# A change to a kernel

A Trainium2 kernel in raw Bass. Each change is traced through the code before it is run; then its result is given, and at the end why.

## The inputs

From the reference program:

~~~python
D_MODEL = 1024
BATCH = 1
SEQ = 512
DEPTH = 1
CTX_LEN = 256
GRID_W = 64
D_MIX = D_MODEL
HEAD_DIM = 64
ATT_HEADS = 8
ATT_KV_HEADS = 2
GQA_GROUP = ATT_HEADS // ATT_KV_HEADS
D_ATT = ATT_HEADS * HEAD_DIM
D_ATT_KV = ATT_KV_HEADS * HEAD_DIM
ATT_SCALE = HEAD_DIM ** -0.5
ROPE_THETA = 10000.0
ROPE_PAIRS = HEAD_DIM // 4
Q_BLOCK = 128
RWKV_HEADS = 8
RWKV_HEAD = 64
D_RWKV = RWKV_HEADS * RWKV_HEAD
D_DECAY_LORA = 64
D_AAA_LORA = 64
D_GATE_LORA = 128
D_RWKV_IN = 3 * D_RWKV + D_DECAY_LORA + D_AAA_LORA + D_GATE_LORA
D_IN = D_ATT + 2 * D_ATT_KV + D_RWKV_IN
ATT_CUTS = (D_ATT, D_ATT + D_ATT_KV, D_ATT + 2 * D_ATT_KV)
RWKV_CUTS = (D_RWKV, 2 * D_RWKV, 3 * D_RWKV, 3 * D_RWKV + D_DECAY_LORA,
             3 * D_RWKV + D_DECAY_LORA + D_AAA_LORA)
N_EXPERTS = 16
CAPACITY_FACTOR = 2
D_EXPERT = D_MODEL
N_MOD = 6
LN_EPS = 1e-5
RMS_EPS = 1e-6
GN_EPS = 64e-5
L2_EPS = 1e-12
ALPHA = (2.0 * DEPTH) ** 0.25
BETA = (8.0 * DEPTH) ** -0.25
DEPTH_2 = 2
N_HEADS_DIL = 6
def setup_inputs(seed=0):
    out = dict(first_inputs(seed))
    for name, value in second_inputs(seed + 1).items():
        if name != "x":
            out[name + "_2"] = value
    return out
def setup_inputs(seed=0):
    import zlib
    import numpy as np
    out = dict(_drawn_inputs(seed))
    spreads = {}
    factors = {'q_gain': 8.0,
     'k_gain': 8.0,
     'decay_up': 8.0,
     'lnx_g': 4.031,
     'lnx_b': 8.0,
     'diff_subln_gain_2': 4.851}
    for name, (base, spread) in spreads.items():
        noise = np.random.default_rng([zlib.crc32(name.encode()), seed]).standard_normal(out[name].shape)
        drawn = base * np.exp(spread * noise) if base else spread * noise
        out[name] = __import__('jax').numpy.asarray(drawn.astype(out[name].dtype))
    for name, factor in factors.items():
        out[name] = (out[name] * factor).astype(out[name].dtype)
    return out
~~~

## The kernel

This version passes the check below. Parts that the changes do not touch are left out, as marked.

~~~python
from contextlib import ExitStack
import math
import numpy as np
import concourse.bass as bass
from concourse import mybir
F32 = mybir.dt.float32
F32R = mybir.dt.float32r
ALU = mybir.AluOpType
ACT = mybir.ActivationFunctionType
AX = mybir.AxisListType
P = 128
D = 1024
KD = D // P
T, TC = 512, 256
NT, NTC = T // P, TC // P
NTA = NT + NTC
NALL = T + TC
# ... lines 18 to 22 left out
NF = FF // P
# ... lines 24 to 26 left out
SLOT = 4096
RING = 4
NEG = -1.0e30
def constants():
    t = np.arange(P)
    ident = np.eye(P, dtype=np.float32)
    cum = np.zeros((2, P, 258), np.float32)
# ... lines 34 to 36 left out
    first = (s <= mid) * 1.0
# ... lines 38 to 40 left out
    cum[0, :, 257] = 1.0 - first[:, 0]
    last = (s >= P - 1 - mid) * 1.0
    cum[1, :, 0:128] = (s >= q) * 1.0 - last
    cum[1, :, 128:256] = (s > q) * 1.0 - last
    cum[1, :, 256] = last[:, 0]
    cum[1, :, 257] = 1.0 - last[:, 0]
# ... lines 47 to 58 stand in the diff
    inv = (np.float32(10000.0) ** (-np.arange(16, dtype=np.float32) / np.float32(16))).astype(np.float32)
    ang = np.stack([pos // 64, pos % 64], -1).astype(np.float32)[:, :, None] * inv
    rope = np.stack([np.cos(ang), np.sin(ang)], 1).reshape(NT, P, 64).transpose(1, 0, 2).astype(np.float32)
    slots = np.tile(np.arange(1, CAP + 1, dtype=np.float32), (P, 1))
    x = np.arange(896)[None, :] - 384
    rel = t[:, None] - x
    mult = np.zeros(rel.shape)
# ... lines 66 to 80 left out
    def past(self, *key):
        lane, n = self.known.get(key, ("pe", 0))
        assert not self.final or key in self.known, key
        return self.sems[lane], n
class Lane:
    def __init__(self, name, engine, sem, marks):
        self.name, self.engine, self.sem, self.marks = name, engine, sem, marks
        self.wait_ge = engine.wait_ge
        self.n = 0
    def did(self, ins, *key):
        self.n += 1
        if key:
            self.marks.now[key] = (self.name, self.n)
    def name_last(self, *key):
        self.marks.now[key] = (self.name, self.n)
    def own(self):
        return self.sem, self.n
def build(nc, a, out, known, final, upto, debug):
    ctx = ExitStack()
    marks = Marks(known, final)
    with ctx:
# ... lines 102 to 117 left out
        banks = ctx.enter_context(nc.psum_tensor("banks", [P, 8, 512], F32))
        used = [0]
        def shaped(ap, shape):
            if len(shape) > 1:
                names = " ".join("abcde"[:len(shape)])
                ap = ap.rearrange(f"p ({names}) -> p {names}", **{k: v for k, v in zip("abcde", shape)})
            return ap
        def region(off, *shape):
            n = int(np.prod(shape))
            if off < RING_WORDS:
                assert off + n <= RING_WORDS, (off, shape)
                return shaped(ring[:, off:off + n], shape)
            assert off + n <= ARENA, (off, shape)
            return shaped(arena[:, off - RING_WORDS:off - RING_WORDS + n], shape)
# ... lines 132 to 135 left out
            def take(self, *shape):
                r = region(self.at, *shape)
                self.at += int(np.prod(shape))
                assert self.at <= self.end, ("arena", self.at, self.end)
                return r
# ... lines 141 to 152 left out
        past = marks.past
        V, S, TE, G = nc.vector, nc.scalar, nc.tensor, nc.gpsimd
        views = {"final_x": None}
        def program(l_):
# ... lines 157 to 198 left out
            def stage(name, fence=True, **fns):
                if me.name == "sp":
                    stages.append(name)
                    return
                fn = fns.get(me.name)
                if fn is not None:
                    if stages and fence:
                        for other in ("pe", "act", "dve", "pool"):
                            me.wait_ge(*past("end", stages[-1], other))
                    fn(me)
                me.name_last("end", name, me.name)
                stages.append(name)
# ... lines 211 to 226 left out
            def products(name, groups, act_extra=None, dve_extra=None, pool_fn=None, units=(), depth=2, fence=True, before=None, presplit=0):
# ... lines 228 to 280 left out
            def copy_out(dst, view=lambda b: b):
                def read(l, bank):
                    if l is act:
                        l.did(S.activation(dst, view(bank), ACT.Copy).then_inc(l.sem, 1))
                    else:
                        l.did(V.tensor_copy(dst, view(bank)).then_inc(l.sem, 1))
# ... lines 287 to 292 left out
            ident = keep.take(P)
# ... lines 294 to 548 left out
                    def read(l, bank, j=j, t0=t0, t1=t1, o=o):
                        if j >= 2 and t0 == 0:
                            l.wait_ge(*past("shifted", j - 2))
                        l.did(S.activation(pb[:, j % 2, t0 + o:t1 + o], bank[:, 0:t1 - t0], ACT.Copy).then_inc(l.sem, 1),
                              "projected", j, t0)
# ... lines 554 to 570 left out
            def attention(name, heads, width, score, val, dst, scale, bufs, bias=None, lam=None, need=(), diags=None):
# ... lines 572 to 593 left out
                def f_pe(l):
                    for k in need:
                        l.wait_ge(*smalls[k])
                    def turn(u):
                        i, h, t = units[u]
                        l.wait_ge(*past(name, "P", u))
                        for g in range((n_key[t] + 3) // 4):
# ... lines 601 to 603 left out
                            for j in range(4 * g, min(4 * g + 4, n_key[t])):
                                turned = banks[:, b, (j - 4 * g) * P:(j - 4 * g + 1) * P]
# ... lines 606 to 611 left out
                            l.did(ins.then_inc(l.sem, 1), name, "turned", u, g)
# ... lines 613 to 635 left out
                            l.did(ins.then_inc(l.sem, 1), name, "S", u)
# ... lines 637 to 640 left out
                def f_dve(l):
                    def finish(u):
# ... lines 643 to 648 left out
                        p1 = sb(u)[:, 0:w]
# ... lines 650 to 662 left out
                                                         op0=ALU.mult, op1=ALU.add).then_inc(l.sem, 1), name, "P", u)
                        else:
                            l.did(V.tensor_scalar(p1, p1, c[:, 4:5], None, ALU.mult).then_inc(l.sem, 1), name, "P", u)
# ... lines 666 to 697 left out
                                               ACT.Copy).then_inc(l.sem, 1), name, "T", u, g)
# ... lines 699 to 721 left out
            def part_two():
                hole = Stack(base.at, base.at + KD * NALL)
# ... lines 724 to 743 left out
                def qk_dve(l):
# ... lines 745 to 777 left out
                    for t in range(NT):
# ... lines 779 to 789 left out
                        l.did(V.tensor_tensor(t2, r3, r4, ALU.add).then_inc(l.sem, 1))
# ... lines 791 to 805 left out
                def qk_pool(l):
                    l.did(G.memset(pad2, 0.0).then_inc(l.sem, 1), "pad2_clear")
                    l.did(G.tensor_copy(wide2, sel[:, 0:1].to_broadcast([P, P])).then_inc(l.sem, 1), "wide2")
                stage("qk_norm", pe=qk_pe, dve=qk_dve, act=qk_act, pool=qk_pool)
                gs = []
                for k in range(4):
                    def read(l, bank, k=k):
                        for h in range(2):
                            hs = slice(64 * h, 64 * h + 64)
                            copy_out(qz[hs, 2 * k + h, :], lambda b, hs=hs: b[hs, :])(l, bank)
# ... lines 816 to 818 left out
                def zero_q(l):
                    for h in range(NH):
                        z = 64 - 64 * (h % 2)
                        l.did(G.memset(qz[z:z + 64, h, :], 0.0).then_inc(l.sem, 1))
# ... lines 823 to 837 left out
            def part_three():
                low = Stack(0, RING * SLOT)
                hole = Stack(base.at, base.at + KD * NALL)
                sft_at = base.at + KD * NALL + 64
                high = after_proj.branch()
                high.at -= NT * 768 + NTC * 256
# ... lines 844 to 856 stand in the diff
                both = lambda v: v.rearrange("p q (x c) -> p q x c", x=3)[:, :, 0::2, :]
                ytm = high.take(NT, 512)
# ... lines 859 to 880 stand in the diff
                kd, bb = pre.take(2, 4, P), pre.take(2, 4, P)
                E1, Em, E0 = pre.take(2, 4, P), pre.take(2, 4, P), pre.take(2, 4, P)
                order = [[4, 5, 0, 1, 2, 3], [5, 4, 3, 2, 1, 0]]
                small("rwkv", [(masks, a["k_gram"].rearrange("d p n -> p d n")),
                               (levm, a["k_lev"].rearrange("d p l n -> p d l n")),
                               (cum, a["k_cum"].rearrange("d p n -> p d n")),
# ... lines 887 to 904 left out
                def gates_pool(l):
                    l.did(G.memset(upd[64:128], 0.0).then_inc(l.sem, 1))
                    l.did(G.memset(upi[0:64], 0.0).then_inc(l.sem, 1))
                stage("rwkv_gates", act=gates, dve=gates_dve, pool=gates_pool)
                gs = []
                for j in range(4):
                    for t0, t1 in ((0, T), (T, NALL)):
                        def read(l, bank, j=j, t0=t0, t1=t1):
                            l.did(V.tensor_scalar(sq[:, j, t0:t1], bank[:, 0:t1 - t0], L2_EPS ** 2, None, ALU.max).then_inc(l.sem, 1),
                                  "kk_squares")
# ... lines 915 to 928 left out
                    l.did(S.activation(sq, sq, ACT.Exp, scale=-0.5).then_inc(l.sem, 1), "kk_over")
                def unit_kk(l):
                    l.wait_ge(*past("kk_over"))
                    l.did(V.tensor_tensor(kkn, kkn, sq, ALU.mult).then_inc(l.sem, 1))
# ... lines 933 to 941 stand in the diff
                    nm = f"rwkv{n}"
                    tok = [slice(order[d][n] * P, order[d][n] * P + P) for d in range(2)]
                    gs = []
                    for d in range(2):
                        def read(l, bank, d=d):
                            l.did(V.tensor_tensor(sw[:, d, :], bank, w0[:, d, :], ALU.add).then_inc(l.sem, 1), nm, "w", d)
                        def read_a(l, bank, d=d):
                            l.did(V.tensor_tensor(aa[:, d], four(bank), col4(26 + 4 * d), ALU.add).then_inc(l.sem, 1), nm, "a_in", d)
                        gs.append({"by": "dve", "read": read, "mms": acc(lambda b: b, [(sft[:, 12, tok[d]], upd[:, d, :])])})
                        gs.append({"by": "dve", "read": read_a, "mms": [
                            ("m", (lambda b, j=j: b[:, j * P:(j + 1) * P]), upi[:, d, j * P:(j + 1) * P], sft[:, 12, tok[d]],
                             True, True) for j in range(4)]})
                    def act_x(l):
                        for d in range(2):
                            l.wait_ge(*past(nm, "w", d))
# ... lines 957 to 966 stand in the diff
                            l.did(V.scalar_tensor_tensor(out=kd[:, d], in0=aa[:, d], scalar=-1.0, in1=col4(18), op0=ALU.add,
                                                         op1=ALU.mult).then_inc(l.sem, 1))
                            l.did(V.tensor_tensor(bb[:, d], kkn[:, :, tok[d]], aa[:, d], ALU.mult).then_inc(l.sem, 1))
# ... lines 970 to 976 stand in the diff
                            l.did(S.activation(E1[:, d], four(bank), ACT.Exp, scale=-DECAY_K).then_inc(l.sem, 1))
                            l.did(S.activation(Em[:, d], four(bank), ACT.Exp, scale=DECAY_K).then_inc(l.sem, 1))
                        def read0(l, bank, d=d):
                            l.did(S.activation(E0[:, d], four(bank), ACT.Exp, scale=-DECAY_K).then_inc(l.sem, 1), nm, "exps", d)
# ... lines 981 to 988 left out
                    def dve_y(l):
                        l.wait_ge(*l.own())
                        for d in range(2):
                            l.wait_ge(*past(nm, "exps", d))
                            qs = slice(4 * d, 4 * d + 4)
# ... lines 994 to 1108 stand in the diff
                    def seq_pe(l):
                        for d in range(2):
# ... lines 1111 to 1116 stand in the diff
                                for h in range(2):
# ... lines 1118 to 1130 stand in the diff
                            l.wait_ge(*past(sq_, "U", d))
                            c = order[d][n]
                            if n < NTA - 1:
                                for q in range(4 * d, 4 * d + 4):
                                    TE.matmul(banks[:, 4 + d, js(q)], BKt[:, q, 0, :], both(U_[:, d])[:, q % 4], start=True, stop=False)
                                    ins = TE.matmul(banks[:, 4 + d, js(q)], BKt[:, q, 1, :], both(vtm[:, c])[:, q % 4],
# ... lines 1137 to 1147 left out
                    def seq_act(l):
                        for d in range(2):
                            l.wait_ge(*past(sq_, "Wmade", d))
                            l.did(S.activation(both(W_[:, d]), of_bank(banks[:, d, :]), ACT.Copy).then_inc(l.sem, 1), sq_, "W", d)
                        for d in range(2):
                            l.wait_ge(*past(sq_, "Umade", d))
                            l.did(S.activation(both(U_[:, d]), of_bank(banks[:, 2 + d, :]), ACT.Copy).then_inc(l.sem, 1), sq_, "U", d)
                    def seq_dve(l):
# ... lines 1156 to 1165 left out
                        for d in range(2):
                            c = order[d][n]
                            if n < NTA - 1:
                                l.wait_ge(*past(sq_, "Smade", d))
                                own = sum_[:, d]
                                if n:
# ... lines 1172 to 1175 left out
                                    l.did(V.tensor_tensor(state[:, d], state[:, d], own, ALU.add).then_inc(l.sem, 1))
                                else:
                                    l.did(V.tensor_tensor(state[:, d], four(banks[:, 4 + d, :]), ones2.unsqueeze(1)
                                                          .to_broadcast([P, 4, P]), ALU.mult).then_inc(l.sem, 1))
                            if c < NT:
                                l.wait_ge(*past(sq_, "Ymade", d))
                                first = order[1 - d].index(c) > n
                                if first:
                                    l.did(V.tensor_copy(ytm[:, c, :], banks[:, 6 + d, :]).then_inc(l.sem, 1))
                                else:
                                    l.did(V.tensor_tensor(ytm[:, c, :], banks[:, 6 + d, :], ytm[:, c, :], ALU.add).then_inc(l.sem, 1))
# ... lines 1187 to 1204 left out
                small("lnx", [(lg, a["lnx_g"].to_broadcast([P, 512])), (lb, a["lnx_b"].to_broadcast([P, 512]))],
                      after="rwkv5seq")
# ... lines 1207 to 1209 left out
                def gn_dve(l):
# ... lines 1211 to 1226 left out
                    pairs = lambda ap: ap.rearrange("p (tq x) c -> p tq x c", x=2)
# ... lines 1228 to 1244 left out
            def part_four():
# ... lines 1246 to 1259 left out
                small("ln1", [(xr, a["x"][0].rearrange("(t p) n -> p t n", p=P)),
                              (g1, a["ln1_g"].to_broadcast([P, D])), (b1, a["ln1_b"].to_broadcast([P, D])),
                              (rw, a["router_w"][0].rearrange("(k p) e -> p k e", p=P)), (slots, a["k_slots"])],
                      after="rwkv5seq")
# ... lines 1264 to 1276 left out
                def out_pe(l):
# ... lines 1278 to 1288 left out
                    def turn(t):
                        l.wait_ge(*past(wt, "xh", t))
                        for hf in range(2):
                            for i in range(4):
                                k = 4 * hf + i
                                ins = TE.transpose(banks[:, 2 * t + hf, i * P:(i + 1) * P], xh[:, t, k * P:(k + 1) * P], ident)
                            l.did(ins.then_inc(l.sem, 1), wt, "turned", t, hf)
# ... lines 1296 to 1514 left out
                            l.did(ins.then_inc(l.sem, 1), ex, "turned", q, hf)
# ... lines 1516 to 1717 left out
                        l.did(ins.then_inc(l.sem, 1), name, "turned", t, hf)
# ... lines 1719 to 1766 left out
                        def add(t):
                            l.wait_ge(*past(name, "ysd", t))
                            l.did(V.reciprocal(ss[:, t:t + 1], ss[:, t:t + 1]).then_inc(l.sem, 1))
                            l.wait_ge(*l.own())
                            l.did(V.scalar_tensor_tensor(out=ytmp[:, t % 2, :], in0=ybank(t), scalar=ss[:, t:t + 1], in1=grow,
                                                         op0=ALU.mult, op1=ALU.mult).then_inc(l.sem, 1))
                            l.wait_ge(*l.own())
                            l.did(V.tensor_tensor(x[:, t, :], x[:, t, :], ytmp[:, t % 2, :], ALU.add).then_inc(l.sem, 1), name, "x", t)
# ... lines 1775 to 1844 left out
                            def first(l, bank, f=f):
                                l.did(S.activation(hid[:, f, :], bank, ACT.Sigmoid).then_inc(l.sem, 1), nm, "sig", f)
                            def read(l, bank, f=f):
                                l.wait_ge(*past(nm, "sig", f))
                                l.did(V.tensor_tensor(hid[:, f, :], bank, hid[:, f, :], ALU.mult).then_inc(l.sem, 1))
# ... lines 1850 to 1960 left out
                            def read(l, bank, i=i):
                                if 10 <= i < 13:
                                    if l is act:
                                        l.did(S.activation(qk[:, i, :], bank, ACT.Copy, scale=HD ** -0.5).then_inc(l.sem, 1))
                                    else:
                                        l.did(V.tensor_scalar(qk[:, i, :], bank, HD ** -0.5, None, ALU.mult).then_inc(l.sem, 1))
                                elif i < 3:
                                    for h in range(2):
                                        hs = slice(64 * h, 64 * h + 64)
                                        copy_out(qz_a(2 * i + h)[hs, :], lambda b, hs=hs: b[hs, :])(l, bank)
                                else:
                                    copy_out(qk[:, i, :])(l, bank)
# ... lines 1973 to 2223 left out
            if me.name == "sp":
# ... lines 2225 to 2231 left out
                for name in debug or ():
                    v = views[name]
                    shape = [v.shape[i] for i in range(len(v.shape))]
                    sends.append((nc.dram_tensor("dbg_" + name, shape, F32, kind="ExternalOutput").ap(), v))
# ... lines 2236 to 2279 left out
~~~

## The check

Each version is built for the chip and then run in the instruction-level simulator with its race detector on. The run must end, and the outputs must be finite and agree with the reference within bounds. A version can fail by a data race, a semaphore race, a deadlock, NaN or inf, wrong values, a read of memory that it has not written, or a refusal by the build. The simulator fills memory that was never written with NaN and refuses most reads of bytes that still belong to an earlier tile. The race detector takes semaphore waits and drains, with what follows from them, as order. Queue order serves between TensorE's matmuls and transposes, except in the row-tile case below; on another engine it does not order a compute instruction's write after an earlier compute instruction's read, whatever the distance. It also counts as data races, when nothing orders them, two engines on one PSUM bank and 32-partition quadrant, reads included; two matmuls from different row tiles of one tiling mode into one bank and quadrant; and two Pool instructions in which different Q7 cores both read or both write the same 16 partitions, the cores being counted from each operand's start partition. A wait on an engine's compute instruction covers its earlier compute instructions. Most reads of SBUF or PSUM bytes last written under another tensor's name are refused, padding included.

## Change 1, to the kernel above

~~~diff
--- before.py
+++ after.py
@@ -47,12 +47,14 @@
     strict = np.stack([(s < q), (s > q)]).astype(np.float32)
     incl = np.stack([(s <= q), (s >= q)]).astype(np.float32)
     gram = np.concatenate([strict, incl, strict, incl], -1)
-    lev = np.zeros((2, P, 7, P), np.float32)
-    for i in range(7):
+    lev = np.zeros((2, P, 5, 32), np.float32)
+    c = s % 32
+    k = np.arange(32)[None, :]
+    for i in range(5):
         n = 1 << i
-        same = (s // (2 * n)) == (q // (2 * n))
-        lev[0, :, i] = same & (s // n < q // n)
-        lev[1, :, i] = same & (s // n > q // n)
+        same = (c // (2 * n)) == (k // (2 * n))
+        lev[0, :, i] = same & (c // n > k // n)
+        lev[1, :, i] = same & (c // n < k // n)
     ones2 = np.kron(np.eye(2), np.ones((64, 64))).astype(np.float32)
     hsel = np.kron(np.eye(2), np.ones((64, 1))).astype(np.float32)
     pos = np.arange(T)
@@ -844,13 +846,15 @@
                 R, K_, V_ = 0, 4, 8
                 CELLS = 8
                 masks = low.take(2, 512)
-                levm = low.take(2, 7, P)
+                levm = low.take(2, 5, 32)
                 cum = low.take(2, 258)
                 ones2 = low.take(P)
                 hsel = low.take(2)
                 w0 = low.take(2, 512)
                 upd, upi = low.take(2, 512), low.take(2, 512)
-                low_cells = [low.take(512) for _ in range(3)]
+                Al = low.take(4, 16, 32)
+                Xp = low.take(16, 32)
+                XTp = low.take(16, 32)
                 big = low.branch()
                 vtm = hole.take(NTA, 4, 192)
                 window = lambda v, q, h: v[:, q % 4, 64 * h:64 * h + 128]
@@ -859,22 +863,22 @@
                 bonus = high.take(NT, 8)
                 kkn = high.take(4, NALL)
                 RA = high.take(CELLS, 256)
-                XT = high.take(CELLS, 2, 256)
+                XTf = high.take(16, P)
+                BK = high.take(CELLS, 2, P)
                 ends = high.take(2, 8)
                 end_old = high.take(2, 4)
                 hop = high.take(2, 4)
                 vdead = Stack(sft_at + V_ * NALL, sft_at + 12 * NALL)
                 BKt = vdead.take(CELLS, 2, P)
                 state = vdead.take(2, 4, P)
-                Am = region(RING * SLOT + 2 * P + 4 * T, CELLS, 2, P)
+                Amf = region(RING * SLOT + 2 * P + 4 * T, 2, 8, P)
                 U_ = region(RING * SLOT + 2 * P + 4 * T, 2, 4, 192)
-                cells_from = hole.at
-                W_ = region(cells_from, 2, 4, 192)
+                W_ = shaped(Al.rearrange("p a b c -> p (a b c)")[:, 0:2 * 4 * 192], (2, 4, 192))
+                Am32, P1s, X64a = (hole.take(512) for _ in range(3))
+                P2s = high.take(512)
+                packed = lambda ap, d: shaped(ap, (16, 32))[:, 8 * d:8 * d + 8, :]
                 sum_at = high.at
-                cell_at = [hole.take(512) for _ in range(3)] + [high.take(512) for _ in range(2)] + low_cells
-                BKz = lambda q, h: cell_at[q][:, h * 256:(h + 1) * 256]
-                P1 = lambda q: cell_at[q][:, 0:256]
-                Al = lambda q: cell_at[q][:, 256:512]
+                lev_sel = stats[:, 192:224]
                 Gm = big.take(CELLS, 2, 512)
                 pre = Stack(big.at - CELLS * 2 * 512)
                 sw, aa = pre.take(2, 512), pre.take(2, 4, P)
@@ -933,9 +937,11 @@
                 def zero_v(l):
                     for t in range(NTA):
                         l.did(G.memset(vtm[:, t, :, 64:128], 0.0).then_inc(l.sem, 1))
+                    l.did(G.memset(XTf, 0.0).then_inc(l.sem, 1))
+                    l.did(G.memset(X64a, 0.0).then_inc(l.sem, 1))
                 products("rwkv_tm", gs, act_extra=over_norm, dve_extra=unit_kk, pool_fn=zero_v)
-                lm = lambda dd, i: levm[:, dd, i, :].unsqueeze(1).to_broadcast([P, 2, P])
-                idb = ident.unsqueeze(1).to_broadcast([P, 2, P])
+                lm = lambda d, i: levm[:, d, i, :].unsqueeze(1).to_broadcast([P, 8, 32])
+                one = lev_sel.unsqueeze(1).to_broadcast([P, 8, 32])
                 col4 = lambda c: cols[:, c:c + 4].unsqueeze(2).to_broadcast([P, 4, P])
                 four = lambda ap: ap.rearrange("p (j n) -> p j n", j=4)
                 def step(n):
@@ -957,10 +963,6 @@
                             l.did(S.activation(sw[:, d, :], sw[:, d, :], ACT.Sigmoid).then_inc(l.sem, 1), nm, "sw", d)
                             l.wait_ge(*past(nm, "a_in", d))
                             l.did(S.activation(aa[:, d], aa[:, d], ACT.Sigmoid).then_inc(l.sem, 1), nm, "a", d)
-                    def zero_pool(l):
-                        for q in range(CELLS):
-                            for h in range(2):
-                                l.did(G.memset(BKz(q, h)[64 - 64 * h:128 - 64 * h, :], 0.0).then_inc(l.sem, 1), nm, "zeros")
                     def dve_x(l):
                         for d in range(2):
                             l.wait_ge(*past(nm, "a", d))
@@ -970,7 +972,7 @@
                             l.wait_ge(*l.own())
                             l.did(V.scalar_tensor_tensor(out=kd[:, d], in0=kd[:, d], scalar=1.0, in1=sft[:, K_:K_ + 4, tok[d]],
                                                          op0=ALU.add, op1=ALU.mult).then_inc(l.sem, 1))
-                    products(nm + "in", gs, act_extra=act_x, dve_extra=dve_x, pool_fn=zero_pool)
+                    products(nm + "in", gs, act_extra=act_x, dve_extra=dve_x)
                     gs = []
                     for d in range(2):
                         def read1(l, bank, d=d):
@@ -994,115 +996,237 @@
                             l.did(V.scalar_tensor_tensor(out=RA[:, qs, 0:P], in0=E0[:, d], scalar=-1.0, in1=kkn[:, :, tok[d]],
                                                          op0=ALU.mult, op1=ALU.mult).then_inc(l.sem, 1))
                             l.did(V.tensor_tensor(RA[:, qs, P:256], E1[:, d], sft[:, R:R + 4, tok[d]], ALU.mult).then_inc(l.sem, 1))
-                            for j in range(4):
-                                for h in range(2):
-                                    hs = slice(64 * h, 64 * h + 64)
-                                    z = BKz(4 * d + j, h)
-                                    l.did(V.tensor_tensor(z[hs, 0:P], Em[hs, d, j], bb[hs, d, j], ALU.mult).then_inc(l.sem, 1))
-                                    l.did(V.tensor_tensor(z[hs, P:256], Em[hs, d, j], kd[hs, d, j], ALU.mult).then_inc(l.sem, 1),
-                                          nm, "scaled", d)
+                            l.did(V.tensor_tensor(BK[:, qs, 0, :], Em[:, d], bb[:, d], ALU.mult).then_inc(l.sem, 1), nm, "scaled_b", d)
+                            l.did(V.tensor_tensor(BK[:, qs, 1, :], Em[:, d], kd[:, d], ALU.mult).then_inc(l.sem, 1), nm, "scaled", d)
                         l.wait_ge(*past(nm + "cum", "read", 5))
                         l.wait_ge(*l.own())
                     products(nm + "cum", gs, dve_extra=dve_y, fence=False)
-                    gs = []
-                    for q in range(CELLS):
-                        d = q // 4
-                        for h in range(2):
-                            hs = slice(64 * h, 64 * h + 64)
-                            z = BKz(q, h)
-                            def read(l, bank, q=q, h=h, d=d):
-                                l.did(V.tensor_tensor(Gm[:, q, h, :], bank, masks[:, d, :], ALU.mult).then_inc(l.sem, 1), nm, "Gm", q, h)
-                            def turned(l, bank, q=q, h=h):
-                                l.did(S.activation(BKt[:, q, :, 64 * h:64 * h + 64], bank[:, 256:384].rearrange("p (e n) -> p e n", e=2),
-                                                   ACT.Copy).then_inc(l.sem, 1), nm, "BKt", q, h)
-                            def read_A(l, bank, q=q, h=h, d=d):
-                                l.wait_ge(*past(nm, "BKt", q, h))
-                                l.did(V.tensor_tensor(Am[:, q, h], bank[:, 0:P], masks[:, 1 - d, 0:P], ALU.mult).then_inc(l.sem, 1), nm, "Am", q, h)
-                            gs.append({"by": "dve", "read": read,
-                                       "after": [(nm, "scaled", d), (nm, "zeros"), (nm + "cum", "read", 5)] if q % 4 == 0 else [],
-                                       "mms": [
-                                ("m", lambda b: b[:, 0:256], z[:, 0:P], RA[:, q, :], True, True),
-                                ("m", lambda b: b[:, 256:512], z[:, P:256], RA[:, q, :], True, True)]})
-                            gs.append({"by": "dve", "first": ("act", turned), "read": read_A, "mms": [
-                                ("m", lambda b: b[:, 0:P], RA[:, q, 0:P], z[:, 0:P], True, True)] + [
-                                ("t", (lambda b, e=e: b[:, 256 + 64 * e:320 + 64 * e]), z[hs, e * P:(e + 1) * P], ident[hs, hs])
-                                for e in range(2)]})
-                    def first_level(l):
-                        for q in range(CELLS):
-                            d = q // 4
-                            l.wait_ge(*past(nm, "Am", q, 1))
-                            l.did(G.tensor_tensor(XT[:, q, :, 0:P], Gm[:, q, :, 0:P], lm(d, 0), ALU.mult).then_inc(l.sem, 1))
-                            l.did(G.tensor_tensor(XT[:, q, :, P:256], Am[:, q], lm(1 - d, 0), ALU.mult).then_inc(l.sem, 1), nm, "XT0", q)
-                    def add_one(l):
-                        for q in range(CELLS):
-                            l.wait_ge(*past(nm, "XT0", q))
-                            x4 = XT[:, q].rearrange("p h (e n) -> p (h e) n", e=2)
-                            l.did(V.tensor_tensor(x4, x4, ident.unsqueeze(1).to_broadcast([P, 4, P]), ALU.add).then_inc(l.sem, 1),
-                                  nm, "X1", q)
-                    products(nm + "gram", gs, dve_extra=add_one, pool_fn=first_level, fence=False)
-                    lv = nm + "lev"
-                    def lev_pool(l):
-                        for i in range(1, 7):
-                            for q in range(CELLS):
-                                if i > 1:
-                                    l.wait_ge(*past(lv, "P1made", i - 1, q))
-                                l.did(G.tensor_tensor(Al(q).rearrange("p (h n) -> p h n", h=2), Am[:, q],
-                                                      lm(1 - q // 4, i), ALU.mult).then_inc(l.sem, 1), lv, "Al", i, q)
-                    def at(r):
-                        return r // CELLS + 1, r % CELLS
-                    def lev_pe(l):
-                        def second(i, q):
-                            l.wait_ge(*past(lv, "P1", i, q))
-                            r = (i - 1) * CELLS + q
-                            if r >= 4:
-                                l.wait_ge(*past(lv, "XT", *at(r - 4)))
-                            b = banks[:, 4 + r % 4, :]
+                    co = nm + "core"
+                    LEVELS = (1, 2, 3, 4)
+                    halves64 = (slice(0, 64), slice(64, P))
+                    quad = lambda b: slice(32 * b, 32 * b + 32)
+                    first = lambda d, b: 2 * b + d
+                    second = lambda d, b: 2 * b + 1 - d
+                    cols_of = lambda bank, g: bank[:, (g % 8) * 32:(g % 8) * 32 + 32]
+                    lower, upper = (lambda d: banks[:, 4 + d, :]), (lambda d: banks[:, 6 + d, :])
+                    of_gram = {1: (2,), 2: (3,), 3: (4,), 4: (5,), 5: (6,), 6: (7,)}
+                    def core_pe(l):
+                        def own_products(d):
+                            l.wait_ge(*past(nm, "scaled_b", d))
+                            for j in range(4):
+                                q = 4 * d + j
+                                for h, hs in enumerate(halves64):
+                                    ins = TE.matmul(banks[:, 2 * d + h, j * P:(j + 1) * P], RA[hs, q, 0:P], BK[hs, q, 0, :],
+                                                    start=True, stop=True)
+                            l.did(ins.then_inc(l.sem, 1), co, "Am_made", d)
+                        def gram(q):
+                            l.wait_ge(*past(nm, "scaled", q // 4))
+                            l.wait_ge(*(past(co, "Gm", q - 2, 1) if q >= 2 else past(co, "Amf", q, 1)))
+                            for e in range(2):
+                                for h, hs in enumerate(halves64):
+                                    ins = TE.matmul(banks[:, 2 * (q % 2) + h, 256 * e:256 * e + 256], BK[hs, q, e, :], RA[hs, q, :],
+                                                    start=True, stop=True)
+                            l.did(ins.then_inc(l.sem, 1), co, "gram", q)
+                        def level_p(i, d):
+                            l.wait_ge(*past(co, "Al", i, d))
+                            l.wait_ge(*past(co, "XT", i - 1, d))
+                            for g in range(8 * d, 8 * d + 8):
+                                for b in range(4):
+                                    ins = TE.matmul(cols_of(lower(d), g)[quad(b)], Al[quad(b), i - 1, g, :], XTp[quad(b), g, :],
+                                                    start=True, stop=True, tile_position=(32 * b, 32 * b))
+                            l.did(ins.then_inc(l.sem, 1), co, "P1_made", i, d)
+                        def level_x(i, d):
+                            l.wait_ge(*past(co, "P1", i, d))
+                            for g in range(8 * d, 8 * d + 8):
+                                for b in range(4):
+                                    ins = TE.matmul(cols_of(upper(d), g)[quad(b)], packed(P1s, d)[quad(b), g % 8, :], Xp[quad(b), g, :],
+                                                    start=True, stop=True, tile_position=(32 * b, 32 * b))
+                            l.did(ins.then_inc(l.sem, 1), co, "X_made", i, d)
+                        def pair_p(d):
+                            l.wait_ge(*past(co, "XT", 4, d))
+                            for g in range(8 * d, 8 * d + 8):
+                                for b in range(2):
+                                    f, s_ = first(d, b), second(d, b)
+                                    ins = TE.matmul(cols_of(lower(d), g)[quad(f)], Amf[quad(s_), d, g % 8, quad(f)],
+                                                    XTf[quad(s_), g, quad(s_)], start=True, stop=True, tile_position=(32 * s_, 32 * f))
+                            l.did(ins.then_inc(l.sem, 1), co, "P1_made", 5, d)
+                        def pair_x(d):
+                            l.wait_ge(*past(co, "P1", 5, d))
+                            for g in range(8 * d, 8 * d + 8):
+                                for b in range(2):
+                                    f, s_ = first(d, b), second(d, b)
+                                    p1 = packed(P1s, d)[quad(f), g % 8, :]
+                                    ins = TE.matmul(cols_of(upper(d), g)[quad(f)], Xp[quad(f), g, :], p1, start=True, stop=True,
+                                                    tile_position=(32 * f, 32 * f))
+                                    if b == d:
+                                        ins = TE.matmul(cols_of(upper(d), g)[quad(s_)], p1, Xp[quad(f), g, :], start=True, stop=True,
+                                                        tile_position=(32 * f, 32 * s_))
+                            l.did(ins.then_inc(l.sem, 1), co, "X_made", 5, d)
+                        def whole_p(d):
+                            fs, ss_ = halves64[d], halves64[1 - d]
+                            l.wait_ge(*past(co, "XT64", d))
+                            l.wait_ge(*past(co, "X64", d))
+                            for g in range(8):
+                                ins = TE.matmul(lower(d)[fs, g * 64:g * 64 + 64], Amf[ss_, d, g, fs], XTf[ss_, 8 * d + g, ss_],
+                                                start=True, stop=True, tile_position=(64 - 64 * d, 64 * d))
+                            l.did(ins.then_inc(l.sem, 1), co, "P2_made", d)
+                        def whole_x(d):
+                            fs = halves64[d]
+                            l.wait_ge(*past(co, "P2", d))
+                            for g in range(8):
+                                ins = TE.matmul(upper(d)[fs, g * 64:g * 64 + 64], X64a[fs, g * 64:g * 64 + 64], P2s[fs, g * 64:g * 64 + 64],
+                                                start=True, stop=True, tile_position=(64 * d, 64 * d))
+                            l.did(ins.then_inc(l.sem, 1), co, "XT_made", d)
+                        def turn(u):
                             for h in range(2):
-                                p1 = P1(q)[:, h * P:(h + 1) * P]
-                                tt = XT[:, q, h, P:256]
-                                ins = TE.matmul(b[:, h * 256:h * 256 + P], tt, p1, start=True, stop=True)
-                                if i < 6:
-                                    ins = TE.matmul(b[:, h * 256 + P:h * 256 + 256], p1, tt, start=True, stop=True)
-                            l.did(ins.then_inc(l.sem, 1), lv, "XTmade", i, q)
-                        for i in range(1, 7):
-                            for q in range(CELLS):
-                                l.wait_ge(*past(lv, "Al", i, q))
-                                if i > 1:
-                                    l.wait_ge(*past(lv, "XT", i - 1, q))
-                                else:
-                                    l.wait_ge(*past(nm, "X1", q))
-                                r = (i - 1) * CELLS + q
-                                if r >= 4:
-                                    l.wait_ge(*past(lv, "P1", *at(r - 4)))
-                                b = banks[:, r % 4, :]
-                                for h in range(2):
-                                    ins = TE.matmul(b[:, h * P:(h + 1) * P], Al(q)[:, h * P:(h + 1) * P], XT[:, q, h, 0:P],
-                                                    start=True, stop=True)
-                                l.did(ins.then_inc(l.sem, 1), lv, "P1made", i, q)
-                                if q >= 3:
-                                    second(i, q - 3)
-                            for q in range(CELLS - 3, CELLS):
-                                second(i, q)
-                    def lev_act(l):
-                        for i in range(1, 7):
-                            for q in range(CELLS):
-                                l.wait_ge(*past(lv, "P1made", i, q))
-                                if i > 1:
-                                    l.wait_ge(*past(lv, "XTmade", i - 1, q))
-                                l.did(S.activation(P1(q), banks[:, ((i - 1) * CELLS + q) % 4, 0:256], ACT.Copy).then_inc(l.sem, 1), lv, "P1", i, q)
-                    def lev_dve(l):
-                        for i in range(1, 7):
-                            for q in range(CELLS):
-                                l.wait_ge(*past(lv, "XTmade", i, q))
-                                b = banks[:, 4 + ((i - 1) * CELLS + q) % 4, :].rearrange("p (h n) -> p h n", h=2)
-                                w = 256 if i < 6 else P
-                                l.did(V.tensor_tensor(XT[:, q, :, 0:w], b[:, :, 0:w], XT[:, q, :, 0:w], ALU.add).then_inc(l.sem, 1), lv, "XT", i, q)
-                    stage(lv, fence=False, pe=lev_pe, act=lev_act, dve=lev_dve, pool=lev_pool)
+                                l.wait_ge(*past(co, "Gm", 6 + u, h))
+                            for c in range(2):
+                                for q2 in range(2):
+                                    for e in range(2):
+                                        ins = TE.transpose(banks[:, 2 * u + c, (2 * q2 + e) * P:(2 * q2 + e + 1) * P],
+                                                           BK[:, 4 * u + 2 * c + q2, e, :], ident)
+                            l.did(ins.then_inc(l.sem, 1), co, "turned", u)
+                        l.wait_ge(*past(nm + "cum", "read", 5))
+                        own_products(0)
+                        own_products(1)
+                        gram(0)
+                        gram(1)
+                        for i in LEVELS:
+                            level_p(i, 0)
+                            level_p(i, 1)
+                            for q in of_gram[i]:
+                                gram(q)
+                            level_x(i, 0)
+                            level_x(i, 1)
+                        pair_p(0)
+                        pair_p(1)
+                        for q in of_gram[5]:
+                            gram(q)
+                        pair_x(0)
+                        pair_x(1)
+                        for q in of_gram[6]:
+                            gram(q)
+                        whole_p(0)
+                        whole_p(1)
+                        turn(0)
+                        whole_x(0)
+                        whole_x(1)
+                        turn(1)
+                    def core_act(l):
+                        def own_parts(d):
+                            for h in range(2):
+                                l.wait_ge(*past(co, "Am_made", d))
+                                l.did(S.activation(Amf[:, d, 4 * h:4 * h + 4, :], four(banks[:, 2 * d + h, :]), ACT.Copy).then_inc(l.sem, 1),
+                                      co, "Amf", d, h)
+                            l.wait_ge(*l.own())
+                            for b in range(4):
+                                l.did(S.activation(packed(Am32, d)[quad(b)], Amf[quad(b), d, :, quad(b)], ACT.Copy).then_inc(l.sem, 1))
+                            l.name_last(co, "Am32", d)
+                        def p1(i, d):
+                            l.wait_ge(*past(co, "P1_made", i, d))
+                            l.did(S.activation(packed(P1s, d), lower(d)[:, 0:256].rearrange("p (g n) -> p g n", n=32), ACT.Copy)
+                                  .then_inc(l.sem, 1), co, "P1", i, d)
+                        own_parts(0)
+                        own_parts(1)
+                        for i in LEVELS:
+                            for d in range(2):
+                                p1(i, d)
+                        for d in range(2):
+                            l.wait_ge(*past(co, "X", 4, d))
+                            for b in (2 * d, 2 * d + 1):
+                                l.did(S.activation(shaped(X64a, (8, 64))[quad(b), :, 32 * (b % 2):32 * (b % 2) + 32], packed_x(d)[quad(b)],
+                                                   ACT.Copy).then_inc(l.sem, 1))
+                            p1(5, d)
+                        for d in range(2):
+                            f, s_ = first(d, d), second(d, d)
+                            l.wait_ge(*past(co, "XT64", d))
+                            l.did(S.activation(shaped(X64a, (8, 64))[quad(s_), :, 32 * (f % 2):32 * (f % 2) + 32],
+                                               upper(d)[quad(s_), 0:256].rearrange("p (g n) -> p g n", n=32), ACT.Copy)
+                                  .then_inc(l.sem, 1), co, "X64", d)
+                        for d in range(2):
+                            fs = halves64[d]
+                            l.wait_ge(*past(co, "P2_made", d))
+                            l.did(S.activation(P2s[fs], lower(d)[fs], ACT.Copy).then_inc(l.sem, 1), co, "P2", d)
+                        for u in range(2):
+                            l.wait_ge(*past(co, "turned", u))
+                            for c in range(2):
+                                l.did(S.activation(BKt[:, 4 * u + 2 * c:4 * u + 2 * c + 2].rearrange("p q e n -> p (q e n)"),
+                                                   banks[:, 2 * u + c, :], ACT.Copy).then_inc(l.sem, 1), co, "BKt", u)
+                    packed_x = lambda d: Xp[:, 8 * d:8 * d + 8, :]
+                    def core_dve(l):
+                        def gm(q, h):
+                            l.wait_ge(*past(co, "gram", q))
+                            l.did(V.tensor_tensor(Gm[:, q, h, :], banks[:, 2 * (q % 2) + h, :], masks[:, q // 4, :], ALU.mult)
+                                  .then_inc(l.sem, 1), co, "Gm", q, h)
+                        def turned(i, d):
+                            l.wait_ge(*l.own())
+                            if i < 4:
+                                l.did(V.transpose(XTp[:, 8 * d:8 * d + 8, :].rearrange("p g n -> p (g n)"),
+                                                  packed_x(d).rearrange("p g n -> p (g n)")).then_inc(l.sem, 1), co, "XT", i, d)
+                            else:
+                                for b in range(4):
+                                    l.did(V.transpose(XTf[quad(b), 8 * d:8 * d + 8, quad(b)], packed_x(d)[quad(b)]).then_inc(l.sem, 1),
+                                          co, "XT", i, d)
+                        def begin(d):
+                            l.wait_ge(*past(co, "Am32", d))
+                            l.did(V.tensor_tensor(packed_x(d), packed(Am32, d), lm(d, 0), ALU.mult).then_inc(l.sem, 1))
+                            l.wait_ge(*l.own())
+                            l.did(V.tensor_tensor(packed_x(d), packed_x(d), one, ALU.add).then_inc(l.sem, 1), co, "X", 0, d)
+                            turned(0, d)
+                        def add(i, d):
+                            l.wait_ge(*past(co, "X_made", i, d))
+                            l.did(V.tensor_tensor(packed_x(d), upper(d)[:, 0:256].rearrange("p (g n) -> p g n", n=32), packed_x(d), ALU.add)
+                                  .then_inc(l.sem, 1), co, "X", i, d)
+                            turned(i, d)
+                        def pairs(d):
+                            l.wait_ge(*past(co, "X_made", 5, d))
+                            for b in range(2):
+                                f, s_ = first(d, b), second(d, b)
+                                l.did(V.tensor_copy(XTf[quad(f), 8 * d:8 * d + 8, quad(s_)],
+                                                    upper(d)[quad(f), 0:256].rearrange("p (g n) -> p g n", n=32)).then_inc(l.sem, 1),
+                                      co, "XT64", d)
+                        def wholes(d):
+                            fs, ss_ = halves64[d], halves64[1 - d]
+                            l.wait_ge(*past(co, "XT_made", d))
+                            l.did(V.tensor_copy(XTf[fs, 8 * d:8 * d + 8, ss_], upper(d)[fs].rearrange("p (g n) -> p g n", n=64))
+                                  .then_inc(l.sem, 1), co, "XTf", d)
+                        begin(0)
+                        gm(0, 0)
+                        begin(1)
+                        gm(0, 1)
+                        gm(1, 0)
+                        gm(1, 1)
+                        for i in LEVELS:
+                            add(i, 0)
+                            for q in of_gram[i]:
+                                gm(q, 0)
+                            add(i, 1)
+                            for q in of_gram[i]:
+                                gm(q, 1)
+                        pairs(0)
+                        for q in of_gram[5]:
+                            gm(q, 0)
+                        pairs(1)
+                        for q in of_gram[5]:
+                            gm(q, 1)
+                        for q in of_gram[6]:
+                            gm(q, 0)
+                            gm(q, 1)
+                        wholes(0)
+                        wholes(1)
+                    def core_pool(l):
+                        for d in range(2):
+                            l.wait_ge(*past(co, "Am32", d))
+                            for i in LEVELS:
+                                l.did(G.tensor_tensor(Al[:, i - 1, 8 * d:8 * d + 8, :], packed(Am32, d), lm(d, i), ALU.mult)
+                                      .then_inc(l.sem, 1), co, "Al", i, d)
+                    stage(co, fence=False, pe=core_pe, act=core_act, dve=core_dve, pool=core_pool)
                     sq_ = nm + "seq"
                     js = lambda q: slice((q % 4) * P, (q % 4 + 1) * P)
                     of_bank = lambda b: b.rearrange("p (q x c) -> p q x c", q=4, x=2)
                     def seq_pool(l):
-                        l.wait_ge(*past(lv, "XTmade", 6, CELLS - 1))
+                        for d in range(2):
+                            l.wait_ge(*past(co, "P2_made", d))
                         for d in range(2):
                             for v in (W_, U_):
                                 l.did(G.memset(v[:, d, :, 64:128], 0.0).then_inc(l.sem, 1), sq_, "zeros", d)
@@ -1111,6 +1235,7 @@
                             v = vtm[:, order[d][n]]
                             if n:
                                 l.wait_ge(*past(sq_, "state", d))
+                            l.wait_ge(*past(co, "BKt", 0))
                             for q in range(4 * d, 4 * d + 4):
                                 if n:
                                     TE.matmul(banks[:, d, js(q)], RA[:, q, 0:P], state[:, d, q % 4, :], start=True, stop=False)
@@ -1118,13 +1243,14 @@
                                     ins = TE.matmul(banks[:, d, js(q)], Gm[:, q, h, 256:384], window(v, q, h),
                                                     start=(n == 0 and h == 0), stop=(h == 1))
                             l.did(ins.then_inc(l.sem, 1), sq_, "Wmade", d)
-                        l.wait_ge(*past(lv, "XT", 6, CELLS - 1))
                         for d in range(2):
+                            l.wait_ge(*past(co, "XTf", d))
+                            l.wait_ge(*past(co, "BKt", 1))
                             l.wait_ge(*past(sq_, "zeros", d))
                             l.wait_ge(*past(sq_, "W", d))
                             for q in range(4 * d, 4 * d + 4):
                                 for h in range(2):
-                                    ins = TE.matmul(banks[:, 2 + d, js(q)], XT[:, q, h, 0:P], window(W_[:, d], q, h),
+                                    ins = TE.matmul(banks[:, 2 + d, js(q)], XTf[:, 8 * d + 4 * h + q % 4, :], window(W_[:, d], q, h),
                                                     start=(h == 0), stop=(h == 1))
                             l.did(ins.then_inc(l.sem, 1), sq_, "Umade", d)
                         for d in range(2):
~~~

### Trace

1. Hunks in order.
- constants: `lev` becomes (2, P, 5, 32), masks inside a 32-block, with the direction swapped.
- low stack: `levm` shrinks. `Al` (4,16,32), `Xp` and `XTp` replace `low_cells`.
- high/hole: `XT` splits into `XTf` and `BK`. `Amf` is laid over `U_`, and `W_` over `Al`. `Am32, P1s, X64a` come from hole and `P2s` from high, so `sum_at` moves. `lev_sel = stats[:, 192:224]` is new.
- zero_v: memsets of `XTf` and `X64a`. `lm` is redefined and `one` is new.
- step: `zero_pool` goes, and dve_y writes `BK` with marks "scaled_b" and "scaled".
- gram and lev stages become `core`, on banks 0-7.
- seq: waits on "P2_made", "BKt" and "XTf"; lhsT comes from `XTf`.

2. Space. Low: 1024 + 320 + 516 + 128 + 2 + 1024 + 2048 + 2048 + 512 + 512 = 8134 words. `Gm` adds 8192, giving 16326, under RING*SLOT = 16384. Hole: vtm 4608 + 1536 = 6144 = KD*NALL, exact. High: `XTf` + `BK` = 4096, as `XT` was. `P2s` moves `sum_at` up 512 words. The line that makes `sum_` and the stack's end are left out, so that total cannot be formed.

3. Is the block algebra right? For d=0 `Am_made` holds rows = later token, columns = source. The new mask `c // n > k // n` keeps the lower part, so `Xp` is T = (I-A)^-1 inside each 32-block. level_p: Al^T X^T = (X Al)^T. level_x: X Al X. pair_p for d=0, b=0: f=0, s_=1, A_10^T T_1^T lands in quad 0. pair_x gives T_10^T for `XTf[quad(0), .., quad(1)]`, and for b == d also T_10 in quad 1 for `X64a`. For d=1, b=1: f=3, s_=2, the mirror. whole_p and whole_x repeat this with 64-row halves. The seq index `8 * d + 4 * h + q % 4` matches `Amf[:, d, 4 * h:4 * h + 4, :]`. The algebra closes, provided level 0 adds an exact identity.

4. Row tiles and banks. own_products and gram put row half h only into banks with parity h. gram(0) reuses banks 0,1 after Amf(0,1); gram(1) takes 2,3 after Amf(1,1); gram(7) waits for Gm(5,1). level_p and level_x keep row tile b in quadrant b of banks 4+d and 6+d. pair_p changes the row tile of quadrant f in bank 4+d, after `past(co, "XT", 4, d)`, which follows X_made 4 and so P1_made 4. pair_x writes quadrant s_ from row tile f after P1 5, behind the same chain. whole_p waits for XT64 and X64. turn(0) takes banks 0,1 after both Gm(6,h); turn(1) takes 2,3 after Gm(7,h). No two row tiles of one mode meet unordered.

5. Can the reads collide? ACT's X64 read of bank 6, quadrant 1, follows XT64(0), after the DVE reads of quadrants 0 and 2. ACT P1(i,d) reads bank 4+d, and PE rewrites it only after its P1 wait. DVE reads bank 6+d in add, and the next level_x there follows XT(i). In seq, banks 0,1 wait for BKt 0, banks 2,3 for BKt 1, banks 4,5 are free through P2, and 6,7 through XTf. Closed.

6. SBUF reuse. Add(2,0) overwrites `packed_x(0)`, read earlier by the DVE transpose. X_made(2,0) follows P1(2,0), P1_made(2,0) and XT(1,0), so the transpose is done. `P1s` is rewritten by P1(2,0) after P1_made(2,0), issued after level_x(1,0), whose completion it covers. `Gm` over `Em`, `bb` and `kd`: dve_y ends with `l.wait_ge(*l.own())`. The `U_`/`W_` memsets wait for both "P2_made", after every PE read of `Amf` and `Al`.

7. Does Pool lose a fence with `zero_pool`? Its `Al` writes overlie the last step's `W_`. `past(co, "Am32", d)` follows ACT, which follows PE's Am_made, and PE passed the fence of the `in` stage, covering Pool's memset too. Closed by that chain.

8. Is there a wait cycle? PE: gram(0) needs Amf(0,1); gram(2) needs Gm(0,1). DVE: begin(0), gm(0,0), begin(1), gm(0,1). begin(1) needs Am32(1), which ACT makes from own_products(1), issued before gram(0). Middle: gram(4), at level 3, needs Gm(2,1), made after add(1,1). End: gram(7) needs Gm(5,1) from level 4; turn(0) needs Gm(6,1), after pairs(1), which needs pair_x(1), issued earlier. No cycle.

9. Who writes the constant zero parts? `XTf` blocks on the unused side and `X64a` corners (quad 0, columns 32:64 for d=0) get memsets once in zero_v, and no later printed line overwrites them. Whether `sq`, still read in that stage, shares those bytes is in left-out lines.

10. Operand legality. `V.transpose` works in 32x32 blocks by the Trainium skill's VectorE page. XTp gets [128, 256]; the level-4 form passes a [32, 8, 32] view with an output step of 128. The skill does not say how a 3-D view is taken. `tile_position` values match the operands' start partitions: (64 - 64d, 64d) for whole_p starts at ss_ and fs.

11. Who writes `lev_sel`? begin(d) reads it: `V.tensor_tensor(packed_x(d), packed_x(d), one, ALU.add)`, with `one = lev_sel.unsqueeze(1).to_broadcast([P, 8, 32])`. By step 3 these 32 columns must hold 1 where column = partition % 32, else 0. The old code added `ident`, a [P, P] tile. The diff adds no constant for a 32-wide identity, no DMA in `small("rwkv", ...)`, and no copy of `ident` quadrants into `stats[:, 192:224]`. gates_pool, printed whole, clears only `upd` and `upi`. zero_v clears only vtm, `XTf` and `X64a`. No core lane writes `lev_sel` before begin(0).

12. Could unchanged code fill it? The allocation of `stats` and its other uses are left out. The old levels needed no mod-32 identity, and no other printed line names `stats[:, 192:224]`. If statistics had been left there, the inverse would be finite and wrong. If the slice is the unused tail of a scratch tile, it is unwritten and `begin(d)` reads it at level 0. The wait right before the add is `l.wait_ge(*l.own())`, which names no particular producer: it would cover an earlier VectorE writer, so it does not tell whether there is one.

13. Weighing. Banks, row tiles, aliases and waits close. The first fault met is the read of `lev_sel` in begin(0) of step 0, on every schedule, with no printed writer. A slice picked as free space points to never-written memory. Stale finite values, giving wrong results, rank second; the unseen `sum_` end and the 3-D transpose rank below. The forecast is a read of memory that was never written.

Verdict before the run: it reads memory that it has not written, or goes out of bounds (chance of passing: 21 in 100).

### Result

The version passed the check. It also gave the right result on a Trainium2 chip.

## Why change 1 passed

A near version failed with a data race:

~~~text
PsumBankConflict: PSUM bank conflict (core 0): PE WRITE(banks) and the earlier Activation READ(banks) both use PSUM bank 0, partitions 0-31, and nothing orders them: the earlier instruction is Activation instruction #283 and engine PE is only synchronized with Activation instructions through #282.
Prior Instruction I-20402 : ACT Activation wait:S[pe_results]>=258 out=[dt.float32@arena_set+19112:[[36824, 128], [1, 512]]] in=[dt.float32@banks_set:[[4096, 128], [1, 512]], 0, 1, 0] func=ActivationFunctionType.Copy  update:S[act_results]++1
[cut]
~~~

From that version to this one:

~~~diff
--- before.py
+++ after.py
@@ -939,4 +939,5 @@
                         l.did(G.memset(vtm[:, t, :, 64:128], 0.0).then_inc(l.sem, 1))
                     l.did(G.memset(XTf, 0.0).then_inc(l.sem, 1))
+                    l.did(G.memset(X64a, 0.0).then_inc(l.sem, 1))
                 products("rwkv_tm", gs, act_extra=over_norm, dve_extra=unit_kk, pool_fn=zero_v)
                 lm = lambda d, i: levm[:, d, i, :].unsqueeze(1).to_broadcast([P, 8, 32])
@@ -1235,4 +1236,5 @@
                             if n:
                                 l.wait_ge(*past(sq_, "state", d))
+                            l.wait_ge(*past(co, "BKt", 0))
                             for q in range(4 * d, 4 * d + 4):
                                 if n:
@@ -1244,4 +1246,5 @@
                         for d in range(2):
                             l.wait_ge(*past(co, "XTf", d))
+                            l.wait_ge(*past(co, "BKt", 1))
                             l.wait_ge(*past(sq_, "zeros", d))
                             l.wait_ge(*past(sq_, "W", d))
~~~

The change hands `BKt` to the core stage. ACT copies the transposes out of banks 0 to 3: `banks[:, 2 * u + c, :]`, for u = 0 and 1. The call that makes the seq stage is left out, but the message above, in which nothing orders PE behind ACT, shows that no fence stands between. PE's first new writes there are W into `banks[:, d, js(q)]`, banks 0 and 1, then U into banks 2 and 3. What keeps banks 0 and 1 apart is `l.wait_ge(*past(co, "BKt", 0))` before W. Before U stands `l.wait_ge(*past(co, "BKt", 1))`, but `l.wait_ge(*past(sq_, "W", d))` already orders banks 2 and 3, because ACT makes its W copies after all its `BKt` copies. Both c copies share one key, so each wait covers the later copy and the one before it.

The near version lacked both waits. Its message names a PE write against an Activation read of bank 0, with PE synchronized only through #282. Likely #282 is the second P2 copy, which `whole_x(1)` waits for, and #283 the first `BKt` copy. Before the W matmuls the only other printed wait in seq is on `state`, which is DVE work, and it stands only for n above 0. The wait on W does cover #283, but it comes after PE has written banks 0 and 1. The message states the rule: one bank and its partitions, with nothing ordering the two. The Trainium skill's PSUM page adds that such an overlap raises `PSUM_COLLISION` on the chip. The near version on a chip is not run. The near version also lacked the `X64a` memset, whose corners `whole_x` reads; the message does not concern that.

The trace in hindsight. Step 11 went wrong, and steps 12 and 13 built on it. It took "no printed writer" of `lev_sel = stats[:, 192:224]` for "no writer", although the allocation of `stats` and its other uses are left out. The slice is an explicit, exact 32-column range and is used as `one`, right beside the mask `lm(d, 0)`. The result shows that those columns hold what level 0 needs, so an unprinted line fills them; which one is unknown. The printed code supported only an open question, not a fault certain on every schedule.

Step 5 did name the decisive place, "banks 0,1 wait for BKt 0, banks 2,3 for BKt 1", and step 9 named the `X64a` corners. The verdict should have rested there. The word counts of step 2, the tile and bank tracing of step 4 and the lane order of step 8 recount correctly. Step 10 left the 3-D `V.transpose` open; the run accepts it.

To carry over. When a new stage leaves ACT copies of PSUM banks as its last work and the next stage starts without a fence, check that PE waits, directly or through another engine, for those copies, or for a later ACT compute instruction, before it writes those banks. A slice whose allocation and other uses are left out is an open question, not an unwritten read.
